# A change to a kernel

A Trainium2 kernel in Tile. Each change is traced through the code before it is run; then its result is given, and at the end why.

## The inputs

From the reference program:

~~~python
D_MODEL = 1024
BATCH = 1
SEQ = 2048
DEPTH = 2
GRID_W = 64
CTX_LEN = 256
N_MIXERS = 2
RMS_EPS = 1e-6
RW_HEAD = 64
RW_WIDTH = D_MODEL
RW_HEADS = RW_WIDTH // RW_HEAD
W_LORA = 64
A_LORA = 64
RW_IN_COLS = 4 * RW_WIDTH + 2 * (W_LORA + A_LORA)
RW_MIX_COLS = 3 * RW_WIDTH + 2 * (W_LORA + A_LORA)
GN_EPS = 64e-5
DA_HEADS = 8
DA_HEAD = 64
DA_VHEAD = 2 * DA_HEAD
DA_QW = DA_HEADS * 2 * DA_HEAD
DA_VW = DA_HEADS * DA_VHEAD
DA_GW = DA_VW
DA_IN_COLS = 2 * DA_QW + DA_VW + DA_GW
SUBLN_EPS = 1e-5
ROPE_THETA = 10000.0
ROPE_FREQS = DA_HEAD // 4
Q_BLOCK = 128
N_A = (DEPTH + 1) // 2
N_B = DEPTH // 2
kernel_name = "hybrid_rwkv7_diffattn_prefix_flow_block"
_drawn_inputs = setup_inputs
def setup_inputs(seed: int = 0) -> dict:
    key = jax.random.key(seed)
    ks = jax.random.split(key, 26)
    f32 = jnp.float32
    nrm = lambda k, shape, s: jax.random.normal(k, shape, f32) * s
    D = D_MODEL
    return {
        "x": nrm(ks[0], (BATCH, SEQ, D), 1.0),
        "c": nrm(ks[1], (BATCH, D), 1.0),
        "ctx": nrm(ks[2], (BATCH, CTX_LEN, D), 1.0),
        "c_ctx": nrm(ks[3], (D,), 1.0),
        "ada_w": nrm(ks[4], (DEPTH, D, 3 * D), 0.5 * D ** -0.5),
        "ada_b": nrm(ks[5], (DEPTH, 3 * D), 0.02),
        "norm_g": 1.0 + nrm(ks[6], (DEPTH, D), 0.02),
        "rw_in": nrm(ks[7], (N_A, D, RW_IN_COLS), D ** -0.5),
        "rw_mu": jax.random.uniform(ks[8], (N_A, RW_MIX_COLS), f32),
        "rw_w0": jax.random.uniform(ks[9], (N_A, 2, RW_WIDTH), f32, minval=-6.0, maxval=-1.0),
        "rw_w2": nrm(ks[10], (N_A, 2, W_LORA, RW_WIDTH), 0.1 * W_LORA ** -0.5),
        "rw_a0": nrm(ks[11], (N_A, 2, RW_WIDTH), 0.1),
        "rw_a2": nrm(ks[12], (N_A, 2, A_LORA, RW_WIDTH), 0.1 * A_LORA ** -0.5),
        "rw_kk": 0.85 + nrm(ks[13], (N_A, RW_WIDTH), 0.05),
        "rw_ka": 1.0 + nrm(ks[14], (N_A, RW_WIDTH), 0.05),
        "rw_rk": nrm(ks[15], (N_A, RW_HEADS, RW_HEAD), 0.1),
        "rw_gn_g": 1.0 + nrm(ks[16], (N_A, RW_WIDTH), 0.02),
        "rw_gn_b": nrm(ks[17], (N_A, RW_WIDTH), 0.02),
        "rw_out": nrm(ks[18], (N_A, RW_WIDTH, D), RW_WIDTH ** -0.5),
        "da_in": nrm(ks[19], (N_B, D, DA_IN_COLS), D ** -0.5),
        "da_qn": 1.0 + nrm(ks[20], (N_B, DA_HEAD), 0.02),
        "da_kn": 1.0 + nrm(ks[21], (N_B, DA_HEAD), 0.02),
        "da_lam": nrm(ks[22], (N_B, 4, DA_HEAD), 0.1),
        "da_subln": 1.0 + nrm(ks[23], (N_B, DA_VHEAD), 0.02),
        "da_out": nrm(ks[24], (N_B, DA_VW, D), DA_VW ** -0.5),
    }
def setup_inputs(seed=0):
    import zlib
    import numpy as np
    out = dict(_drawn_inputs(seed))
    spreads = {}
    factors = {'norm_g': 6.375,
     'rw_w2': 63.92,
     'rw_a0': 7.344,
     'rw_a2': 7.547,
     'rw_gn_g': 64.0,
     'rw_gn_b': 64.0,
     'da_qn': 56.609,
     'da_kn': 64.0,
     'da_lam': 8.0,
     'da_subln': 64.0,
     'rw_kk': 8.0}
    for name, (base, spread) in spreads.items():
        noise = np.random.default_rng([zlib.crc32(name.encode()), seed]).standard_normal(out[name].shape)
        drawn = base * np.exp(spread * noise) if base else spread * noise
        out[name] = jnp.asarray(drawn.astype(out[name].dtype))
    for name, factor in factors.items():
        out[name] = (out[name] * factor).astype(out[name].dtype)
    return out
~~~

## The kernel

This version passes the check below. Parts that the changes do not touch are left out, as marked.

~~~python
import itertools
import math
from contextlib import ExitStack, contextmanager
import numpy as np
import concourse.bass as bass
import concourse.tile as tile
from concourse import mybir
from concourse.masks import make_identity
F32 = mybir.dt.float32
F32R = mybir.dt.float32r
I32 = mybir.dt.int32
AF = mybir.ActivationFunctionType
ALU = mybir.AluOpType
AX = mybir.AxisListType
PSUM = bass.MemoryType.PSUM
DRAM = bass.MemoryType.DRAM
D = 1024
NCTX = 256
NLAT = 2048
T = NCTX + NLAT
KT = 8
CH = 64
NCH = T // CH
NPAIR = 8
# ... lines 25 to 27 left out
def bcast(ap, dim, n):
    ap = ap.unsqueeze(dim)
    shape = list(ap.shape)
    shape[dim] = n
    return ap.broadcast_to(shape)
# ... lines 33 to 35 left out
def in_order(k, *engines):
# ... lines 37 to 39 left out
    last = {}
    for ins in k.nc.cur_bb.bb.instructions[start:]:
        if ins.engine in engines:
            if ins.engine in last:
                k.tc.add_manual_dep(
# ... lines 45 to 71 left out
    k.nc.vector.tensor_tensor(dst_l, ps, dst_h.bitcast(F32), op=ALU.subtract)
# ... lines 73 to 76 left out
def setup(k, st):
    nc, tc, I = k.nc, k.tc, k.I
    con = st.enter_context(tc.tile_pool(name="con", bufs=1))
# ... lines 80 to 83 left out
    with tc.tile_pool(name="p0", bufs=1) as p0, tc.tile_pool(name="p0w", bufs=3) as p0w, \
            tc.tile_pool(name="p0ps", bufs=2, space=PSUM) as pps:
        vecs = []
        for tag, lst in (("va", VEC_A), ("vb", VEC_B)):
            rows = p0.tile([128, 128], F32, name=f"rows_{tag}")
            nc.vector.memset(rows, 0.0)
            at = 0
# ... lines 91 to 98 left out
            ps = pps.tile([128, 512], F32, name="ps")
# ... lines 100 to 102 left out
            at = 0
# ... lines 104 to 110 left out
        for j, nm in enumerate((("c", 0), ("c_ctx", None))):
# ... lines 112 to 123 left out
        for c0 in range(lo, hi, width):
# ... lines 125 to 139 left out
    ps = bank()
# ... lines 141 to 155 left out
def norm_rows(k, pool, x, junk):
# ... lines 157 to 160 left out
    rs = rsqrt(k, pool, ss, 1, "nm")
    nc.vector.tensor_scalar(x, x, rs, None, op0=ALU.mult)
def flip_mod(k, layer, which, psum, xn, h, share):
    for half in range(2):
# ... lines 165 to 168 left out
    ps = psum()
# ... lines 170 to 180 left out
GROUPS = (
# ... lines 182 to 189 left out
def phase1(k):
    nc, tc, I, S = k.nc, k.tc, k.I, k.S
    vec = k.vec
    with ExitStack() as st:
# ... lines 194 to 234 left out
        bank = lambda pool, name: lambda: pool.tile([128, 512], F32, name=name)
        mmb, msb, uqb = bank(mm, "mmps"), bank(ms, "msps"), bank(uq, "uqps")
        v3 = lambda t: t.rearrange("p (a b) -> p a b", b=64)
# ... lines 238 to 249 left out
        with tc.tile_pool(name="p1a", bufs=3) as wa, tc.tile_pool(name="p1f", bufs=7) as xf:
            first = [prepare(i, xf, 4) for i in range(7)]
            acc = [uqb()]
            for j, _ in enumerate(modulation(k, 0, 0, 4, 4, lambda: wa.tile([128, 2048], F32, name="ada"), acc,
# ... lines 254 to 264 left out
        tiles = {i: prepare(i, xp, 0) for i in range(7, T // 128)}
# ... lines 266 to 278 left out
        columns = iter([c for _ in GROUPS for c in [4 * D, 4 * D + 128] +
                        [q * D + p * 128 for p in range(NPAIR) for q in (1, 0, 2, 3)]])
# ... lines 281 to 289 left out
        def project(col):
            at, wH, wL = ready.pop()
            assert at == col
            weights()
            acc = [mmb() for _ in blocks]
            for kt in range(KT):
                for wt, ht, last in ((wH, hH, False), (wH, hL, False), (wL, hH, True)):
                    for a, (b0, b1) in zip(acc, blocks):
                        nc.tensor.matmul(a[:, :b1 - b0], wt[:, kt, :], ht[:, kt, b0:b1],
                                         start=(kt == 0 and wt is wH and ht is hH), stop=(kt == KT - 1 and last))
            return acc
        def shifted(acc, mi, name, bufs=None):
            U = up.tile([128, 772], F32, name="U")
            for a, (b0, b1) in zip(acc, blocks):
                nc.scalar.copy(U[:, b0:b1], a[:, :b1 - b0])
            m = up.tile([128, 768], F32, name=name, bufs=bufs)
            at = 0
            for c0, _, n in segs:
                sl = slice(at, at + n)
                nc.gpsimd.tensor_tensor(m[:, sl], U[:, c0 - 1:c0 - 1 + n], U[:, c0 + 1:c0 + 1 + n], op=ALU.add)
                nc.scalar.activation(U[:, c0:c0 + n], U[:, c0:c0 + n], AF.Copy, scale=omu[:, mi:mi + 1])
                nc.vector.scalar_tensor_tensor(m[:, sl], m[:, sl], hmu[:, mi:mi + 1], U[:, c0:c0 + n],
                                               op0=ALU.mult, op1=ALU.add)
                at += n
            return m
        def streams(d, g, p, pc, thw, tha, kk, km, rm, uks):
            nc.gpsimd.tensor_scalar(thw, thw, -HALF_DECAY, -HALF_DECAY, op0=ALU.mult, op1=ALU.add)
            cum, mk = (thw, smask[:, :768]) if d == 0 else (thw[:, ::-1], smask[:, 768:0:-1])
            nc.vector.tensor_tensor_scan(cum, mk, cum, 0.0, ALU.mult, ALU.add)
            E1 = E1s[d]
            c3 = v3(thw)
            incl = E1[:, :, 1:65] if d == 0 else E1[:, :, 0:64]
            excl = E1[:, :, 0:64] if d == 0 else E1[:, :, 1:65]
            nc.scalar.activation(incl, c3, AF.Exp)
            E2 = up.tile([128, 12, 64], F32, name="E2", bufs=1)
            nc.scalar.activation(E2, c3, AF.Exp, scale=-1.0)
# ... lines 326 to 333 stand in the diff
            uks.append(uk)
            nc.vector.tensor_tensor(BK[:, :, 1 - d, :], v3(uk), E2, op=ALU.mult)
            nc.vector.scalar_tensor_tensor(E2, v3(tha), 1.0, E2, op0=ALU.add, op1=ALU.mult)
            nc.vector.scalar_tensor_tensor(BK[:, :, d, :], E2, 0.5, v3(kk), op0=ALU.mult, op1=ALU.mult)
            for t, nm in ((QR, "qr"), (BK, "bk")):
                yield lambda queue, t=t, nm=nm: queue.dma_start(
                    out=S[nm][d, 12 * g:12 * g + 12, :, p].rearrange("n c s t -> c n (s t)"),
                    in_=t.rearrange("c n s t -> c n (s t)"))
        w2s = []
        def lora_weights(p):
            cs = slice(p * 128, (p + 1) * 128)
            w2 = wp.tile([128, 4, 128], F32, name="w2r", bufs=1)
            for j, (nm, d) in enumerate((("rw_w2", 0), ("rw_w2", 1), ("rw_a2", 0), ("rw_a2", 1))):
                for half in range(2):
                    nc.sync.dma_start(out=w2[half * 64:half * 64 + 64, j, :], in_=I[nm][0, d, :, cs])
            w2H = wp.tile([128, 4, 128], F32R, name="w2H", bufs=1)
            w2L = wp.tile([128, 4, 128], F32R, name="w2L", bufs=1)
            split_evac(k, w2H, w2L, w2)
            w2s.append((w2H, w2L))
        gates, vtok = [None, None], None
        def bonus(p, pc, uks, rm, vm, gs, segs, out):
            nc.vector.tensor_tensor(uks[0], uks[0], uks[1], op=ALU.add)
            nc.vector.scalar_tensor_tensor(uks[0], rm, rkv[:, pc], uks[0], op0=ALU.mult, op1=ALU.mult)
            yield
            bv = vm
            for b in range(2):
                ps = msb()
                bs = slice(384 * b, 384 * b + 384)
# ... lines 362 to 365 left out
            at = 0
            for c0, t0, n in segs:
                sl = slice(at, at + n)
                nc.vector.scalar_tensor_tensor(bv[:, sl], bv[:, sl], hgb[:, pc], sg[:, c0:c0 + n],
# ... lines 370 to 375 left out
        for g in range(len(GROUPS)):
            ew, _, _, segs = GROUPS[g]
# ... lines 378 to 386 left out
            for j, nm in enumerate(("w", "a")):
# ... lines 388 to 394 left out
                for d in range(2):
                    s = sp.tile([128, 768], F32R, name=f"st_{nm}{d}")
                    me, other = (slice(0, 64), slice(64, 128)) if d == 0 else (slice(64, 128), slice(0, 64))
# ... lines 398 to 400 left out
            def lora_out(d, j, w2H, w2L, p):
                nm, bias = (("w", hw0), ("a", ha0))[j]
# ... lines 403 to 412 left out
            for p in range(NPAIR):
# ... lines 414 to 425 left out
                rm = shifted(acc, p, "rm")
# ... lines 427 to 438 left out
                kk = up.tile([128, 768], F32, name="kk", bufs=1)
# ... lines 440 to 453 left out
                def by_token(vtok):
# ... lines 455 to 463 left out
                    if p % 2 == 1:
                        for a in range(2):
                            c0 = a * 512 + (p - 1) * 64
# ... lines 467 to 469 left out
                def second():
                    tha.append(lora_out(1, 1, w2H, w2L, p))
                    if p + 1 < NPAIR:
                        lora_weights(p + 1)
                    stores = list(streams(1, g, p, pc, thw[1], tha[1], kk, km, rm, uks))
                    late = stores[1:] if end else []
                    for store in stores[:len(stores) - len(late)]:
                        store(nc.sync)
                    return late
                if end:
                    by_token(vtok)
                    late = second()
                    pending = bonus(p, pc, uks, rm, vm, gs, segs, out)
                    next(pending)
                    next(pending)
                gacc = project(3 * D + p * 128)
                sg = up.tile([128, 772], F32, name="sg", bufs=1)
                for a, (b0, b1) in zip(gacc, blocks):
                    nc.scalar.activation(sg[:, b0:b1], a[:, :b1 - b0], AF.Tanh, scale=0.5)
                    nc.vector.scalar_tensor_tensor(sg[:, b0:b1], sg[:, b0:b1], 1.0, a[:, :b1 - b0],
                                                   op0=ALU.add, op1=ALU.mult)
                gates[p % 2] = sg
                if not end:
                    vtok = by_token(vtok)
                if p < len(nxt):
                    next(tiles[nxt[p]])
                if not end:
                    second()
                    pending = bonus(p, pc, uks, rm, vm, gs, segs, out)
                    next(pending)
        for _ in pending:
            pass
        for store in late:
            store(nc.scalar)
# ... lines 504 to 606 stand in the diff
            yield
            nc.vector.transpose(Dg[LO].rearrange(ji), N[LO])
            yield
# ... lines 610 to 632 stand in the diff
                    nc.tensor.matmul(ps[e, h], Tt[m, c], U[m, c, uc], start=(h == 0), stop=True, skip_group_check=True)
# ... lines 634 to 797 stand in the diff
    for k0 in range(0, KT, kts):
        raw = raw_pool.tile([128, kts, n], F32, name="wraw")
        k.nc.sync.dma_start(out=raw, in_=src[k0 * 128:(k0 + kts) * 128].rearrange("(a p) c -> p a c", p=128))
        split_evac(k, dst_h[:, k0:k0 + kts], dst_l[:, k0:k0 + kts], raw)
def matmul_split(k, ps, sH, sL, mH, mL, k0=0, k1=KT):
    for kt in range(k0, k1):
        for s, m, last in ((sH, mH, False), (sH, mL, False), (sL, mH, True)):
            k.nc.tensor.matmul(ps, s(kt), m(kt), start=(kt == 0 and s is sH and m is mH),
                               stop=(kt == KT - 1 and last))
READ = "B A A H M0 M1 A G N B R R M2 R N A M3 B N N"
def readout(k):
    nc, tc, S = k.nc, k.tc, k.S
    with ExitStack() as st:
        pool = lambda name, bufs, **kw: st.enter_context(tc.tile_pool(name=name, bufs=bufs, **kw))
        small = pool("p3z", 2)
        op = pool("p3o", 2)
        sp = pool("p3s", 2)
        xp = pool("p3x", 3)
        yp = pool("p3y", 2)
        gp = pool("p3g", 2)
        wps = [pool(f"p3w{half}", 1) for half in range(2)]
        hp = pool("p3h", 2)
        mm = pool("p3mm", 4, space=PSUM)
        tp = pool("p3t", 4, space=PSUM)
        mmb = lambda: mm.tile([128, 512], F32, name="mmps")
        tpb = lambda: tp.tile([128, 512], F32, name="tps")
        flat = lambda t: t.rearrange("p a b -> p (a b)")
        ab = lambda t: t.rearrange("p (a b) v -> p a b v", a=2)
        gates = k.gates
        wH, wL = ([wps[half].tile([128, KT, 512], F32R, name=name) for half in range(2)] for name in ("woH", "woL"))
        def rows(i, first):
            ts = slice(128 * i, 128 * i + 128)
            of = op.tile([128, 16, 64], F32, name="of")
            ob = op.tile([128, 16, 64], F32, name="ob")
            sgg = gp.tile([128, NPAIR, 128], F32, name="sgg")
            bv = gp.tile([128, NPAIR, 128], F32, name="bv")
# ... lines 834 to 854 left out
            for half in range(2):
                hs = slice(4 * half, 4 * half + 4)
# ... lines 857 to 866 left out
        def product(i, yH, yL):
# ... lines 868 to 870 left out
            def products():
                for half in range(2):
                    ps = mmb()
                    for k0 in range(0, KT, 4):
                        matmul_split(k, ps, lambda kt: yH[:, kt], lambda kt: yL[:, kt], lambda kt: wH[half][:, kt],
                                     lambda kt: wL[half][:, kt], k0, k0 + 4)
                        yield ps
# ... lines 878 to 897 left out
        N = T // 128
# ... lines 899 to 910 left out
        def split(q):
            for j, raw in enumerate(raws.pop(q)):
                at = slice(4 * j, 4 * j + 4)
# ... lines 914 to 916 left out
        step = lambda g: next(g, None)
# ... lines 918 to 942 left out
        none = iter(())
        norms, last = none, None
        with in_order(k, *engines):
            for j in range(N + 1):
# ... lines 947 to 950 left out
                if j < N:
                    products, sums, following = product(order[j], *y)
                else:
                    products, following = none, none
# ... lines 955 to 972 left out
                norms, last = following, lambda sums=sums, ps=ps: sums(1, ps[1])
# ... lines 974 to 977 left out
def in_weights(k, pool, ready, n):
    if n % 2 == 0:
        ready.append([pool.tile([128, KT, 512], F32R, name=name) for name in ("wH", "wL")])
# ... lines 981 to 989 left out
def rope_tables():
    rows = np.repeat(np.arange(NLAT // 64), 64).astype(np.float32)
    cols = np.tile(np.arange(64), NLAT // 64).astype(np.float32)
    inv = (np.float32(10000.0) ** (-np.arange(16, dtype=np.float32) / np.float32(16))).astype(np.float32)
# ... lines 994 to 999 left out
def project1(k):
    nc, tc, I, S = k.nc, k.tc, k.I, k.S
    with ExitStack() as st:
# ... lines 1003 to 1006 left out
        rp = pool("p4t", 1)
# ... lines 1008 to 1010 left out
        for j, nm in enumerate(("da_qn", "da_kn")):
# ... lines 1012 to 1107 left out
QTL = NLAT // 128
# ... lines 1109 to 1113 left out
    nc, tc, I, S = k.nc, k.tc, k.I, k.S
# ... lines 1115 to 1117 left out
        rp = pool("p5r", 2)
        kp = pool("p5k", 2)
        qp = pool("p5q", 3)
        pp = pool("p5p", 2)
# ... lines 1122 to 1124 left out
        sc = pool("p5sc", 1, space=PSUM)
        tp = pool("p5t", 2, space=PSUM)
# ... lines 1127 to 1136 left out
        one = cp.tile([128, 1], F32, name="one")
# ... lines 1138 to 1191 left out
        tiles = {}
        def scores(n, c, between):
            h, t = divmod(n, QTL)
            qh, ql = queries[n]
            cs = slice(128 * c, 128 * c + 128)
            if c == 0:
                tiles[n] = [pp.tile([128, T], F32, name="p0", bufs=3), pp.tile([128, T], F32, name="p1")]
            m = None
            for g, (g0, g1) in enumerate(zip(GROUP, GROUP[1:])):
                s = sc.tile([128, -(-(g1 - g0) // 512) * 512], F32, name=f"sc{g}")
                for b0 in range(g0, g1, 512):
                    b1 = min(b0 + 512, g1)
                    ks = heads[h].ks[c][:, b0:b1]
                    nc.tensor.matmul(s[:, b0 - g0:b1 - g0], qh[:, cs], ks, start=True, stop=False)
                    nc.tensor.matmul(s[:, b0 - g0:b1 - g0], ql[:, cs], ks, start=False, stop=True)
                least = sp.tile([128, 1], F32, name=f"m{c}{g}")
                nc.vector.tensor_scalar(tiles[n][c][:, g0:g1], s[:, :g1 - g0], -1.0, m, op0=ALU.mult, op1=ALU.min,
                                        accum_out=least)
                m = least
                if g in between:
                    between[g]()
            return m
# ... lines 1214 to 1226 left out
        def values(n):
            h, t = divmod(n, QTL)
            H = heads[h]
            P0 = tiles.pop(n)[0]
            acc = pv.tile([128, 128], F32, name="pv")
            at = {}
            def transpose(b, eng):
                b0, b1 = BANKS[b]
                ps = tp.tile([128, 512], F32, name="tps")
                for c in range(b0, b1, 128):
                    nc.tensor.transpose(ps[:, c - b0:c - b0 + 128], P0[:, c:c + 128], k.ident)
                at[b] = ap.tile([128, 512], F32, name="at", bufs=4)
                (eng.copy if eng is nc.scalar else eng.tensor_copy)(at[b][:, :b1 - b0], ps[:, :b1 - b0])
            def product(b):
                b0, b1 = BANKS[b]
                for c in range(b0, b1, 128):
                    nc.tensor.matmul(acc, at[b][:, c - b0:c - b0 + 128], H.v[:, c // 128], start=(c == 0),
                                     stop=(c == T - 128))
            def close():
                nc.vector.tensor_copy(H.o[:, t], acc)
            def square():
                sq = sp.tile([128, 128], F32, name="sq", bufs=1)
                nc.scalar.activation(sq, H.o[:, t], AF.Square, accum_out=H.ss[:, t:t + 1])
            return transpose, product, close, square
# ... lines 1251 to 1273 left out
        N = nh * QTL
        load_head(0)
        for _ in keys(0):
            pass
        qs = [query(n) for n in range(N)]
        for _ in qs[0]:
            pass
        for _ in qs[1]:
# ... lines 1282 to 1285 left out
        none = iter(())
# ... lines 1287 to 1346 left out
    nc, tc, S = k.nc, k.tc, k.S
# ... lines 1348 to 1351 left out
        mp = pool("p6m", 1)
# ... lines 1353 to 1355 left out
        tp = pool("p6t", 3, space=PSUM)
# ... lines 1357 to 1374 left out
        def products(group, n, before):
            for half in range(2):
                cs = slice(512 * half, 512 * half + 512)
                acc = [mm.tile([128, 512], F32, name="mmps") for _ in group]
                w = D // n
                for c in range(0, 512, w):
                    before((512 * half + c) // w)
                    qs = slice(512 * half + c, 512 * half + c + w)
                    for ps, (i, (x, yH, yL)) in zip(acc, group):
                        matmul_split(k, ps[:, c:c + w], lambda kt: yH[:, kt], lambda kt: yL[:, kt],
                                     lambda kt: wH[:, kt, qs], lambda kt: wL[:, kt, qs])
                for ps, (i, (x, yH, yL)) in zip(acc, group):
                    t = sp.tile([128, 512], F32, name="gated")
                    nc.vector.tensor_tensor(t, ps, gate[:, cs], op=ALU.mult)
                    nc.vector.tensor_tensor(x[:, cs], x[:, cs], t, op=ALU.add)
            for i, (x, yH, yL) in group:
                nc.sync.dma_start(out=k.out[128 * i:128 * i + 128], in_=x)
# ... lines 1392 to 1395 left out
        first = [(i, rows(i)) for i in range(4)]
# ... lines 1397 to 1401 left out
SCRATCH = {
# ... lines 1403 to 1417 left out
def block(tc, ins, out):
    with ExitStack() as st:
        k = Ctx()
        k.nc, k.tc, k.I, k.out = tc.nc, tc, ins, out
        dram = st.enter_context(tc.tile_pool(name="scratch", bufs=1, space=DRAM))
        k.S = {name: dram.tile(shape, F32, name=f"s_{name}") for name, shape in SCRATCH.items()}
        setup(k, st)
        k.dec = k.con.tile([128, 2, NCH, NPAIR], F32, name="dec")
# ... lines 1426 to 1451 left out
~~~

## The check

Each version is built for the chip and then run in the instruction-level simulator with its race detector on. The run must end, and the outputs must be finite and agree with the reference within bounds. A version can fail by a data race, a semaphore race, a deadlock, NaN or inf, wrong values, a read of memory that it has not written, or a refusal by the build. The simulator fills memory that was never written with NaN and refuses most reads of bytes that still belong to an earlier tile. Tile gives a tile its slot at its first write; tiles of one tag take their slots in the order in which the code first writes them, while other ready work may be reordered; a deadlock over slots is found when the kernel is built.

## Change 1, to the kernel above

~~~diff
--- before.py
+++ after.py
@@ -326,8 +326,8 @@
             nc.vector.tensor_copy(k.dec[:, d, 12 * g:12 * g + 12, p], E1[:, :, 64] if d == 0 else E1[:, :, 0])
             QR = up.tile([128, 12, 2, 64], F32, name="QR")
             BK = up.tile([128, 12, 2, 64], F32, name="BK")
-            nc.vector.tensor_tensor(QR[:, :, d, :], v3(kk), excl, op=ALU.mult)
-            nc.vector.tensor_tensor(QR[:, :, 1 - d, :], v3(rm), incl, op=ALU.mult)
+            nc.vector.tensor_tensor(QR[:, :, 0, :], v3(kk), excl, op=ALU.mult)
+            nc.vector.tensor_tensor(QR[:, :, 1, :], v3(rm), incl, op=ALU.mult)
             uk = up.tile([128, 768], F32, name="uk")
             nc.scalar.activation(uk, tha, AF.Identity, scale=hka[:, pc], bias=oka[:, pc])
             nc.vector.tensor_tensor(uk, uk, km, op=ALU.mult)
@@ -504,103 +504,96 @@
 ORDER = (list(range(NCH)), list(range(NCTX // CH - 1, -1, -1)) + list(range(NCH - 1, NCTX // CH - 1, -1)))
 def causal_masks(k, pool):
     nc = k.nc
-    mk = pool.tile([128, 2, 2, 64], F32, name="causal")
+    mk = pool.tile([128, 2, 64], F32, name="causalK")
+    mp = pool.tile([128, 1, 64], F32, name="causalP")
     nc.vector.memset(mk, 1.0)
-    for d in range(2):
-        for slot in range(2):
-            strict = slot == d
-            for half in range(2):
-                v = mk[half * 64:half * 64 + 64, d, slot]
-                step = 1 if d == 0 else -1
-                nc.gpsimd.affine_select(out=v, in_=v, pattern=[[step, 64]], base=-1 if strict else 0,
-                                        channel_multiplier=-step, compare_op=ALU.is_ge, fill=0.0)
-    return mk
-MAIN = "ubgjugbcgujgc"
-TAIL = (7, 12)
-FILL = (1, 4, 7, 9)
+    nc.vector.memset(mp, 1.0)
+    for half in range(2):
+        for v, d, strict in ((mk[:, 0], 1 - half, True), (mk[:, 1], 1 - half, False), (mp[:, 0], half, False)):
+            v = v[half * 64:half * 64 + 64]
+            step = 1 if d == 0 else -1
+            nc.gpsimd.affine_select(out=v, in_=v, pattern=[[step, 64]], base=-1 if strict else 0,
+                                    channel_multiplier=-step, compare_op=ALU.is_ge, fill=0.0)
+    return mk, mp
+LEAD = 5
 def phase2(k):
     nc, tc, S = k.nc, k.tc, k.S
     ident = k.ident
     LO, HI = slice(0, 64), slice(64, 128)
-    LEAD = 9
+    half = (LO, HI)
+    other = (HI, LO)
     with ExitStack() as st:
         pool = lambda name, bufs, **kw: st.enter_context(tc.tile_pool(name=name, bufs=bufs, **kw))
-        c0 = pool("p2z", 1)
         cx = pool("p2x", 1)
-        cb = pool("p2b", 1)
-        ca = pool("p2a", 1)
         ip = pool("p2i", 1)
-        pb = pool("p2pb", LEAD // 2 + 2)
-        c2 = [pool(f"p2c{i}", 1) for i in range(3, LEAD + 2)]
-        kp = pool("p2k", 2)
-        rp = pool("p2r", 3)
-        rs = pool("p2rs", 2)
-        sc = pool("p2sc", 3, space=PSUM)
-        xo = pool("p2xo", 2, space=PSUM)
-        ch = pool("p2ch", 3, space=PSUM)
-        Xs = [cx.tile([128, 16, 64], F32, name=f"X{d}") for d in range(2)]
+        qp = pool("p2q", 2 * (LEAD + 1))
+        kp = pool("p2k", LEAD)
+        pp = pool("p2p", LEAD)
+        bp = pool("p2b", 3)
+        tp = pool("p2t", 2)
+        bt = pool("p2bt", 1)
+        rp = pool("p2r", 2)
+        sc = pool("p2sc", 2, space=PSUM)
+        xo = pool("p2xo", 1, space=PSUM)
+        ch = pool("p2ch", 2, space=PSUM)
         Tt = cx.tile([128, 32, 32], F32, name="Tt")
-        brow = (LO, HI)
-        krow = (HI, LO)
+        Dg = cx.tile([128, 32, 32], F32, name="Dg")
+        U = cx.tile([128, 32, 64], F32, name="U")
+        St = cx.tile([128, 2, NPAIR, 64], F32, name="St")
         f2 = lambda ap: ap.rearrange("p a b -> p (a b)")
         ji = "p i j -> p j i"
         wide = [128, NPAIR, 2, 64]
-        space = lambda pool, name: pool.tile(wide, F32, name=name)
-        BAs, BBs, LAs, LBs = ([space(c0, f"{name}0")] for name in ("BA", "BB", "LA", "LB"))
-        for i in range(1, LEAD + 1):
-            for ring, name in ((LAs, "LA"), (LBs, "LB"), (BAs, "BA"), (BBs, "BB")):
-                if i == 1 or ring is LAs or ring is LBs:
-                    ring.append(space(c2[i - 3] if i > 2 else cb if i == 1 and name[0] == "L" else ca, f"{name}{i}"))
-        Dg = c2[-1].tile([128, 32, 32], F32, name="Dg")
-        U = c2[-1].tile([128, 32, 64], F32, name="U")
-        def load(s):
-            d, n = s % 2, ORDER[s % 2][s // 2]
-            LA, LB = LAs[s % (LEAD + 1)], LBs[s % (LEAD + 1)]
-            BA, BB = BAs[s % 2], BBs[s % 2]
-            for t, nm, rows in ((BA, "bk", LO), (LA, "qr", LO), (BB, "bk", HI), (LB, "qr", HI)):
-                nc.sync.dma_start(out=t[rows], in_=S[nm][d, n, rows])
-            return LA, LB, BA, BB
-        def scores(d, par, loaded, A32, E, Pb):
-            LA, LB, BA, BB = loaded
-            yield LA, LB, Pb
-            br, kr = brow[d], krow[d]
-            for ab in range(2):
-                L, B = ((LA, BA), (LB, BB))[ab]
-                for q in range(2):
-                    ps = sc.tile([128, 4, 2, 64], F32, name="scps")
-                    for j in range(4):
-                        p = 4 * q + j
-                        nc.tensor.matmul(f2(ps[:, j]), f2(B[:, p]), f2(L[:, p]), start=(j == 0), stop=True,
-                                         skip_group_check=True)
-                    prs = slice(4 * q, 4 * q + 4)
-                    h0 = 8 * ab + 4 * q
-                    c0 = 16 * par + h0
-                    for blk in range(2):
-                        r = slice(br.start + 32 * blk, br.start + 32 * blk + 32)
-                        nc.scalar.copy(A32[r, :, c0:c0 + 4].rearrange("p t c -> p c t"),
-                                       ps[r, :, d, 32 * blk:32 * blk + 32])
-                    e, ec = (slice(0, 32), slice(32, 64)) if d == 0 else (slice(96, 128), slice(0, 32))
-                    nc.scalar.copy(E[e, c0:c0 + 4, :], ps[e, :, d, ec])
-                    nc.vector.tensor_tensor(L[krow[ab], prs], ps[kr], bcast(mk[kr, d], 1, 4), op=ALU.mult)
-                    nc.vector.tensor_tensor(Pb[br, h0:h0 + 4], ps[br, :, 1 - d], bcast(mk[br, d, 1 - d], 1, 4),
-                                            op=ALU.mult)
+        nch = getattr(k, "nchunk", NCH)
+        def load(pool, name, nm, d, i):
+            t = pool.tile(wide, F32, name=name)
+            nc.sync.dma_start(out=t, in_=S[nm][d, ORDER[d][i]])
+            return t
+        def values(i):
+            RS = []
+            for d in range(2):
+                t = rp.tile([128, 16, 64], F32, name=f"RS{d}")
+                n = ORDER[d][i]
+                nc.sync.dma_start(out=t[other[d]], in_=S["v"][64 * n:64 * n + 64].rearrange("t (h v) -> t h v", v=64))
+                RS.append(t)
+            return RS
+        def products(q, BK, QR, key):
+            out = [sc.tile([128, 4, 2, 64], F32, name="scps") for _ in range(2)]
+            for j in range(4):
+                for d in range(2):
+                    for ab in range(2):
+                        rows, p = half[ab], 4 * q + j
+                        nc.tensor.matmul(f2(out[ab][(other if key else half)[d], j]), BK[d][rows, p, 1 - d if key else d],
+                                         f2(QR[d][rows, p]), start=(j == 0), stop=True, skip_group_check=True)
+            return out
+        def scores_k(q, BK, QR, KS):
+            for ab, ps in enumerate(products(q, BK, QR, True)):
+                h0 = 8 * ab + 4 * q
+                nc.vector.tensor_tensor(KS[:, h0:h0 + 4], ps, bcast(mk, 1, 4), op=ALU.mult)
+        def scores_b(q, BK, QR, A, Pb, par):
+            for ab, ps in enumerate(products(q, BK, QR, False)):
+                h0 = 8 * ab + 4 * q
+                nc.scalar.copy(A[:, 16 * par + h0:16 * par + h0 + 4], ps[:, :, 0])
+                nc.vector.tensor_tensor(Pb[:, h0:h0 + 4], ps[:, :, 1], bcast(mp[:, 0], 1, 4), op=ALU.mult)
+        lanes = lambda g: slice(32 * g, 32 * g + 32)
+        def invert(A, eng):
+            N = ip.tile([128, 32, 32], F32, name="N", bufs=2)
+            for g in range(4):
+                c0 = 32 * (g % 2)
+                out = N[lanes(g)] if g < 2 else N[lanes(g)].rearrange(ji)
+                nc.vector.transpose(out, A[lanes(g), :, c0:c0 + 32].rearrange("p c t -> p t c"))
+                if g < 3:
                     yield
-        def invert(A32, eng):
-            N = ip.tile([128, 32, 32], F32, name="N", bufs=2)
-            nc.vector.transpose(N[LO], A32[LO])
-            nc.vector.transpose(N[HI].rearrange(ji), A32[HI])
             nc.gpsimd.affine_select(out=N, in_=N, pattern=[[1, 32], [-1, 32]], base=-1, channel_multiplier=0,
                                     compare_op=ALU.is_ge, fill=0.0)
-            yield N
             for m in range(1, 31):
                 t = ip.tile([128, 31 - m, m], F32, name="rank1")
                 eng.tensor_tensor(t, bcast(N[:, m + 1:32, m], 2, m), bcast(N[:, m, 0:m], 1, 31 - m), op=ALU.mult)
                 eng.tensor_tensor(N[:, m + 1:32, 0:m], N[:, m + 1:32, 0:m], t, op=ALU.subtract)
-                if m % 2 == 0:
+                if eng is nc.vector and m % 5 == 0:
                     yield
             nc.gpsimd.memset(N.rearrange("p i j -> p (i j)")[:, 0:1024:33], -1.0)
+            yield N
         def unpack(N):
-            lanes = lambda g: slice(32 * g, 32 * g + 32)
             nc.vector.transpose(Tt[lanes(0)].rearrange(ji), N[lanes(0)].rearrange(ji))
             yield
             nc.vector.transpose(Tt[lanes(3)].rearrange(ji), N[lanes(3)])
@@ -610,23 +603,24 @@
             nc.vector.transpose(Dg[HI].rearrange(ji), N[HI].rearrange(ji))
             yield
         parts = ((slice(0, 32), slice(32, 64), slice(32, 64)), (slice(96, 128), slice(64, 96), slice(0, 32)))
-        def join_rows(E, par):
+        joint = lambda: (sc if more else ch).tile([128, 16, 32], F32, name="scps" if more else "chps")
+        def join_rows(A, par):
             cs = slice(16 * par, 16 * par + 16)
-            ps = ch.tile([128, 16, 32], F32, name="chps")
+            ps = joint()
             for h in range(16):
                 c = 16 * par + h
                 for e, m, uc in parts:
-                    nc.tensor.matmul(ps[m, h], E[e, c], Tt[e, c], start=(h == 0), stop=True, skip_group_check=True)
+                    nc.tensor.matmul(ps[m, h], A[e, c, uc], Tt[e, c], start=(h == 0), stop=True, skip_group_check=True)
             for e, m, uc in parts:
                 nc.scalar.copy(Tt[m, cs], ps[m])
         def join(par):
             cs = slice(16 * par, 16 * par + 16)
             for g in range(4):
-                r = slice(32 * g, 32 * g + 32)
+                r = lanes(g)
                 nc.vector.tensor_scalar(U[r, cs, 32 * (g % 2):32 * (g % 2) + 32], Dg[r, cs], -1.0, None,
                                         op0=ALU.mult)
             yield
-            ps = ch.tile([128, 16, 32], F32, name="chps")
+            ps = joint()
             for h in range(16):
                 c = 16 * par + h
                 for e, m, uc in parts:
@@ -634,164 +628,181 @@
             for e, m, uc in parts:
                 nc.scalar.copy(U[e, cs, uc], ps[e])
             yield
-        def load_keys(q):
-            d, n = q % 2, ORDER[q % 2][q // 2]
-            t = kp.tile(wide, F32, name="BK")
-            nc.sync.dma_start(out=t, in_=S["bk"][d, n])
-            return t
-        def new_rx(i, d):
-            RX = rp.tile([128, 16, 64], F32, name="RX")
-            n = ORDER[d][i]
-            rows = S["v"][64 * n:64 * n + 64].rearrange("t (h v) -> t h v", v=64)
-            nc.sync.dma_start(out=RX[HI, 0:8], in_=rows[:, 0:8])
-            nc.sync.dma_start(out=RX[LO, 8:16], in_=rows[:, 8:16])
-            return RX
-        def turned(BK, KB):
-            for q in range(2):
-                ps = sc.tile([128, 4, 128], F32, name="scps")
+        def turned(d, BK, KB):
+            out = [ch.tile([128, 4, 128], F32, name="chps") for _ in range(2)]
+            for q, ps in enumerate(out):
                 for j in range(4):
                     nc.tensor.transpose(ps[:, j], f2(BK[:, 4 * q + j]), ident)
                 nc.scalar.copy(KB[:, 4 * q:4 * q + 4], ps.rearrange("p j (a c) -> p j a c", a=2))
-                yield
-        def chain(i, d, par, prep, KB):
-            n = ORDER[d][i]
-            LA, LB, Pb = prep
-            br, kr = brow[d], krow[d]
-            RXi = RX[d]
+        def chain(i, QR, KS, Pb, RS, KB):
             last = i + 1 == NCH
-            RS = rs.tile([128, 16, 64], F32, name="RS")
-            nc.sync.dma_start(out=RS[kr], in_=S["v"][64 * n:64 * n + 64].rearrange("t (h v) -> t h v", v=64))
-            if not last:
-                RX[d] = new_rx(i + 1, d)
-            RXn = RX[d]
-            px = []
-            for ab in range(2):
-                ps = xo.tile([128, 8, 64], F32, name="xops")
-                px.append(ps)
-                L = (LA, LB)[ab]
-                for p in range(8):
-                    for rows, slot in ((br, d), (kr, 1 - d)):
-                        nc.tensor.matmul(ps[rows, p], L[:, p, slot], RXi[:, 8 * ab + p], start=(p == 0), stop=False,
-                                         skip_group_check=True)
-                nc.scalar.copy(Xs[d][br, 8 * ab:8 * ab + 8], ps[br])
-            yield
-            pa = ch.tile([128, 8, 64], F32, name="chps")
+            par = i % 2
+            px = [[xo.tile([128, 8, 64], F32, name=f"x{ab}{d}") for d in range(2)] for ab in range(2)]
             for p in range(8):
                 for ab in range(2):
-                    h = 8 * ab + p
-                    nc.tensor.matmul(pa[brow[ab], p], U[:, 16 * par + h], Xs[d][:, h], start=(p == 0), stop=True,
-                                     skip_group_check=True)
-            for ab in range(2):
-                nc.scalar.mul(RS[br, 8 * ab:8 * ab + 8], pa[brow[ab]], -1.0)
-            yield
-            pS = ch.tile([128, 8, 64], F32, name="chps")
-            if not last:
+                    for d in range(2):
+                        h = 8 * ab + p
+                        nc.tensor.matmul(px[ab][d][:, p], f2(KS[other[d], h]), RS[d][other[d], h], start=(p == 0),
+                                         stop=False, skip_group_check=True)
+            for d in range(2):
                 for p in range(8):
                     for ab in range(2):
-                        nc.tensor.matmul(pS[brow[ab], p], KB[:, p, ab], RS[:, 8 * ab + p], start=(p == 0), stop=True,
-                                         skip_group_check=True)
+                        nc.tensor.matmul(px[ab][d][:, p], f2(QR[d][half[ab], p]), St[half[ab], d, p], start=False,
+                                         stop=False, skip_group_check=True)
+                for ab in range(2):
+                    nc.scalar.copy(RS[d][half[d], 8 * ab:8 * ab + 8], px[ab][d][LO])
+            yield
+            pa = [ch.tile([128, 8, 64], F32, name="chps") for _ in range(2)]
             for ab in range(2):
                 for p in range(8):
-                    h = 8 * ab + p
-                    nc.tensor.matmul(px[ab][kr, p], Pb[br, h], RS[br, h], start=False, stop=True,
-                                     skip_group_check=True)
+                    for d in range(2):
+                        h = 8 * ab + p
+                        nc.tensor.matmul(pa[ab][half[d], p], U[half[d], 16 * par + h], RS[d][half[d], h], start=(p == 0),
+                                         stop=True, skip_group_check=True)
+            for d in range(2):
+                for ab in range(2):
+                    nc.scalar.mul(RS[d][half[d], 8 * ab:8 * ab + 8], pa[ab][half[d]], -1.0)
+            yield
+            if not last:
+                for d in range(2):
+                    ps = ch.tile([128, 8, 64], F32, name="chps")
+                    for p in range(8):
+                        for ab in range(2):
+                            nc.tensor.matmul(ps[half[ab], p], KB[d][:, p, ab], RS[d][:, 8 * ab + p], start=(p == 0),
+                                             stop=True, skip_group_check=True)
+                    nc.vector.tensor_tensor(St[:, d], ps, St[:, d], op=ALU.add)
+                    nc.vector.tensor_tensor(St[:, d], St[:, d], bcast(k.dec[:, d, ORDER[d][i]], 2, 64), op=ALU.mult)
+            yield
             for ab in range(2):
-                rows = brow[ab]
-                hs = slice(8 * ab, 8 * ab + 8)
-                if not last:
-                    nc.vector.tensor_tensor(RXi[rows, hs], pS[rows], RXi[rows, hs], op=ALU.add)
-                    nc.vector.tensor_tensor(RXn[rows, hs], RXi[rows, hs], bcast(k.dec[rows, d, n], 2, 64), op=ALU.mult)
-                nc.scalar.copy(RS[kr, hs], px[ab][kr])
-            (nc.sync if i + 4 < NCH else nc.scalar).dma_start(
-                out=S["o"][d, 64 * n:64 * n + 64].rearrange("t (h v) -> t h v", v=64), in_=RS[kr])
-            yield
-        nq = 2 * getattr(k, "nchunk", NCH)
-        prep, tiles, loaded, keys = {}, {}, {}, {}
-        none = inv = iter(())
+                for p in range(8):
+                    for d in range(2):
+                        h = 8 * ab + p
+                        nc.tensor.matmul(px[ab][d][HI, p], Pb[half[d], h], RS[d][half[d], h], start=False, stop=True,
+                                         skip_group_check=True)
+                for d in range(2):
+                    nc.scalar.copy(RS[d][other[d], 8 * ab:8 * ab + 8], px[ab][d][HI])
+            for d in range(2):
+                n = ORDER[d][i]
+                (nc.sync if i + 2 < NCH else nc.scalar).dma_start(
+                    out=S["o"][d, 64 * n:64 * n + 64].rearrange("t (h v) -> t h v", v=64), in_=RS[d][other[d]])
+            yield
         step = lambda g: next(g, None)
-        loaded[0], loaded[1] = load(0), load(1)
-        for i in range(LEAD + 1):
-            for t, rows in ((BAs, HI), (LAs, HI), (BBs, LO), (LBs, LO)):
-                if i < len(t):
-                    nc.gpsimd.memset(t[i][rows], 0.0)
-            if i == 0:
-                mk = causal_masks(k, ca)
-        RX = []
+        none = iter(())
+        mk, mp = causal_masks(k, cx)
+        QR, KS, Pb, BK, BT, RS, KB, A = {}, {}, {}, {}, {}, {}, {}, {}
         for d in range(2):
-            RX.append(new_rx(0, d))
-            nc.gpsimd.memset(RX[d][LO, 0:8], 0.0)
-            nc.gpsimd.memset(RX[d][HI, 8:16], 0.0)
+            BK[0, d], QR[0, d] = load(bp, "BK", "bk", d, 0), load(qp, "QR", "qr", d, 0)
+        nc.gpsimd.memset(St, 0.0)
         nc.gpsimd.memset(U[32:64, :, 0:32], 0.0)
         nc.gpsimd.memset(U[64:96, :, 32:64], 0.0)
-        for d in range(2):
-            nc.gpsimd.memset(Xs[d][krow[d]], 0.0)
-        late = None
-        turn = itertools.cycle((("BK", kp), ("RS", rs)))
+        both = lambda t, i: [t[i, d] for d in range(2)]
+        turn = itertools.cycle((("RS0", rp), ("RS1", rp)))
         def spare():
             name, pool = next(turn)
             return pool.tile([128, D], F32, name=name)
+        def free():
+            return bp.tile([128, D], F32, name="BK")
+        banks = itertools.cycle(f"x{ab}{d}" for ab in range(2) for d in range(2))
         def modulations(parts, space, pool, name):
-            bank = lambda: pool.tile([128, 512], F32, name=name)
+            bank = lambda: pool.tile([128, 512], F32, name=name())
             for layer, lo, hi in parts:
                 yield from modulation(k, layer, lo, hi, 2, space, {lo // 4: bank()}, lambda: space()[0:2, :512], bank)
-        at = (nq - LEAD) % (LEAD + 1)
-        done = itertools.cycle((BAs[0], BBs[0], LAs[at], LBs[at]))
-        free = lambda: next(done).rearrange("p a b c -> p (a b c)")
         mods = [none, none]
         if k.mod:
-            mods = [modulations(((0, 4, 6), (1, 4, 6)), spare, xo, "xops"),
-                    modulations(((1, 0, 4),), free, sc, "scps")]
+            mods = [modulations(((0, 4, 6), (1, 4, 6)), spare, xo, lambda: next(banks)),
+                    modulations(((1, 0, 4),), free, sc, lambda: "scps")]
+        inv0, unp, joins, N = none, none, [none, none], {}
+        def first(A):
+            for N[0] in invert(A, nc.vector):
+                yield
         with in_order(k, mybir.EngineType.PE, mybir.EngineType.DVE, mybir.EngineType.Activation, mybir.EngineType.Pool):
-            for q in range(-LEAD, nq):
-                s = q + LEAD
-                b = c = g = u = j = none
-                if 0 <= q + 1 < nq:
-                    keys[q + 1] = load_keys(q + 1)
-                if q >= 0:
-                    KB = kp.tile(wide, F32, name="KB")
-                    b = turned(keys.pop(q), KB)
-                    c = chain(q // 2, q % 2, q // 2 % 2, prep.pop(q), KB)
+            for m in range(nch + LEAD):
+                i, g = m - LEAD, m // 2
+                more = m < nch
+                par = m % 2
+                def turn_keys(d):
+                    if 0 <= i + 1 < nch:
+                        KB[i + 1, d] = bt.tile(wide, F32, name=f"KB{d}")
+                        turned(d, BT.pop((i + 1, d)), KB[i + 1, d])
+                    if 0 <= i + 2 < nch:
+                        BT[i + 2, d] = load(tp, "BT", "bk", d, i + 2)
+                def fill():
+                    if not more:
+                        step(mods[1])
+                    elif i < -1:
+                        step(mods[0])
+                        step(inv0)
+                c = none
+                if i == -1:
+                    for gen in (mods[0], inv0):
+                        for _ in gen:
+                            pass
+                if 0 <= i + 1 < nch:
+                    RS[i + 1] = values(i + 1)
+                if i >= 0:
+                    c = chain(i, both(QR, i), KS.pop(i), Pb.pop(i), RS.pop(i), both(KB, i))
+                    step(c)
+                    for d in range(2):
+                        del QR[i, d], KB[i, d]
+                if m + 1 < nch:
+                    for d in range(2):
+                        QR[m + 1, d] = load(qp, "QR", "qr", d, m + 1)
+                    BK[m + 1, 0] = load(bp, "BK", "bk", 0, m + 1)
+                group = (i + 1) // 2
+                even = i >= -1 and i % 2 == 1 and i + 1 < nch
+                odd = i >= 0 and i % 2 == 0
+                if even:
+                    unp = unpack(N.pop(group))
+                    joins = [join(0), join(1)]
+                if odd:
+                    step(joins[0])
+                if more:
+                    KS[m] = kp.tile([128, 16, 2, 64], F32, name="KS")
+                    scores_k(0, both(BK, m), both(QR, m), KS[m])
+                fill()
+                if even:
+                    step(unp)
                 step(c)
-                more = q >= -2 and q - q % 4 + 4 < nq
-                if more and q % 4 == 3:
-                    for par in range(2):
-                        join_rows(tiles[q // 4 + 1][1], par)
-                    j, late = join(0), join(1)
-                if more and q % 4 == 2:
-                    unp = unpack(tiles[q // 4 + 1][2])
-                    u = none if q < 0 else unp
-                if more and q % 4 == 3:
-                    u = unp
-                if q >= 0 and q % 4 == 0:
-                    j = late
-                if s < nq:
-                    if s % 4 == 0:
-                        tiles[s // 4] = [ip.tile([128, 32, 32], F32, name="A32", bufs=1),
-                                         ip.tile([128, 32, 32], F32, name="E", bufs=2), None]
-                    A32, E, _ = tiles[s // 4]
-                    if s % 2 == 0:
-                        Pb = pb.tile([128, 16, 64], F32, name="Pb")
-                    g = scores(s % 2, s // 2 % 2, loaded.pop(s), A32, E, Pb)
-                    prep[s] = step(g)
-                who = {"u": u, "j": j, "b": b, "c": c, "g": g}
-                for at, name in enumerate(MAIN):
-                    step(who[name])
-                    if name == "g":
-                        step(inv)
-                    if s >= nq and at in TAIL:
-                        step(mods[1])
-                    if -5 <= q < 0 and at in FILL:
-                        step(mods[0])
-                if q == -2:
-                    for who in (inv, inv, unp, unp, unp):
-                        step(who)
-                if 1 <= s < nq - 1:
-                    loaded[s + 1] = load(s + 1)
-                if s < nq and s % 4 == 3:
-                    inv = invert(A32, nc.vector if s < 4 else nc.gpsimd)
-                    tiles[s // 4][2] = step(inv)
-                    if s >= 4:
-                        for _ in inv:
+                if more:
+                    scores_k(1, both(BK, m), both(QR, m), KS[m])
+                fill()
+                if even:
+                    step(unp)
+                step(c)
+                fill()
+                step(c)
+                fill()
+                if even:
+                    for w in range(2):
+                        join_rows(A[group], w)
+                    A.pop(group)
+                if odd:
+                    step(joins[1])
+                    step(joins[1])
+                if more:
+                    if par == 0:
+                        A[g] = ip.tile([128, 32, 64], F32, name="A", bufs=2)
+                    Pb[m] = pp.tile([128, 16, 64], F32, name="Pb")
+                    scores_b(0, both(BK, m), both(QR, m), A[g], Pb[m], par)
+                if even:
+                    step(unp)
+                turn_keys(0)
+                fill()
+                if more:
+                    scores_b(1, both(BK, m), both(QR, m), A[g], Pb[m], par)
+                    for d in range(2):
+                        del BK[m, d]
+                if m + 1 < nch:
+                    BK[m + 1, 1] = load(bp, "BK", "bk", 1, m + 1)
+                if even:
+                    step(unp)
+                    step(joins[0])
+                turn_keys(1)
+                if more and par == 1:
+                    if g == 0:
+                        inv0 = first(A[0])
+                    else:
+                        for N[g] in invert(A[g], nc.gpsimd):
                             pass
 def split_weights(k, raw_pool, dst_h, dst_l, src, kts=4):
     n = src.shape[1]
~~~

### Trace

1. Hunks, in order.
- `streams`: `QR` slot 0 is now kk·excl (q) and slot 1 rm·incl (r) for both d. `BK` keeps k in slot d, b in slot 1-d.
- `causal_masks`: `mk` [128,2,64], `mp` [128,1,64].
- Pools: SBUF `qp` 12, `kp` 5, `pp` 5, `bp` 3, `tp` 2, `bt` 1, `rp` 2; PSUM `sc` 2, `xo` 1, `ch` 2. New tiles `St`, `Dg`, `U` in `cx`.
- `load`, `values`, `products`, `scores_k`, `scores_b`, `invert`: both directions share one tile.
- `joint`; `join_rows` reads `A[e, c, uc]`.
- `turned`, `chain`: four banks `x{ab}{d}`, state `St`.
- Main loop over m = 0..40, i = m-5.

2. PSUM. `scps` is 512 fp32, one bank, 2 slots; four `x` tags, 1 slot each; `chps` 2 slots. Total 8 banks of 8. It fits.

3. SBUF per partition, KiB: `cx` Tt 4, Dg 4, U 8, St 4, masks under 1; `ip` N 8, rank1 under 1, A 16; QR 48; KS 40; Pb 20; BK 12; BT 8; KB 8; RS 16. About 198, plus `con`, of which `dec` is 2.25 and the rest is left out. The removed version: BA/BB 16, LA/LB 80, Pb 24, Xs 8, Tt/Dg/U 16, ip 8+4+16+1, kp 16, RX 12, RS 8, about 210. The new total is smaller by about 12.

4. Row-tile collisions. The Trainium skill, "PSUM — Partial Sum Buffer", states that TensorE writes from different row tiles into one bank and quadrant collide. The matmul groups of `products` and `chain`:
- `products`: rows `half[ab]`, bank `out[ab]`; one row tile per bank.
- `pa[ab][half[d], p]` from rows `half[d]`: both d share a bank, on disjoint quadrants (rows LO to partitions LO, HI to HI).
- `ps[half[ab], p]` from `KB[d][:, p, ab]`: K=128, a single row tile.
- `px[ab][d]`: three groups, taken in step 5.

5. `px[ab][d][:, p]` covers all 128 partitions. Group one, `f2(KS[other[d], h])`, uses rows `other[d]`. Group two follows directly, `f2(QR[d][half[ab], p])`, rows `half[ab]`, `start=False`, into the same bank.
- x00: HI then LO. x10: HI then HI. x01: LO then LO. x11: LO then HI.
So x00 and x11 change row tile. Issue order at the seam: group one ends p=7 with x00(HI), x01(LO), x10(HI), x11(LO); group two begins x00(LO, column block 0). Between the last HI write to x00 and the first LO write stand x01, x10, x11. The x10 matmul occupies rows HI after x00's, x11 occupies rows LO after x01, and the new x00 write needs rows LO after x11. The Trainium skill, "TensorE: Matmul & The Clock Gate", states matmuls start and end in program order, but tiles overlap with starts a few ns apart. End order does not show the HI write finished before the LO write starts; only array occupancy separates them. No semaphore lies between: same engine, and no reader of `px` comes before the `nc.scalar.copy` after group two. The printed lines hold no wait at this seam; at p=7 of group two, x00 accumulates from rows LO onto the columns written from rows HI. The suspicion stays open.

6. Group four, `px[ab][d][HI, p]` from `Pb[half[d], h]`: it reads `RS[d][half[d]]`, rewritten by `nc.scalar.mul` after `pa`, itself after the copies out of `px`. That chain orders it behind group two.

7. Written-bits. In `products`, `start=(j == 0)` fires once per d, on disjoint partition halves; later j overwrite cleared columns. In `px`, `start=(p == 0)` clears the full bank, p=1..7 overwrite, groups two and four add. Correct.

8. Values. `scores_b` takes `BK[d][rows, p, d]` onto `half[d]`. Step 1's naming needs checking: slot 1-d is uk·E2, with uk built from `km`, so slot 1-d is the key and slot d (from `kk`, `tha`) is b. Step 1 is corrected so. `key` then picks `1 - d`: keys land on `other[d]`, b on `half[d]`, consistent with `turned`, where row block d is b, meeting `RS[d][half[d]]`, and `other[d]` holds v.
Masks: partition half `h` of `mk` serves d=1-h, slot 0 strict, slot 1 inclusive; `mp` serves d=h, inclusive. These match the old `strict = slot == d`, with q in slot d. `px` LO is the q result, HI the r result; the copies take `[LO]` and `[HI]` accordingly. `invert` reads diagonal blocks at column `32 * (g % 2)`; `uc` equals the old `ec` for both parts. `U[half[d], 16 * par + h]` is a 64×64 block; the zero blocks `U[32:64, :, 0:32]` and `U[64:96, :, 32:64]` are memset.

9. First writes. `St` is memset. `RS[d][other[d]]` comes by DMA, `RS[d][half[d]]` by the copy before `pa`. `A[g]` gets c 0..15 at par 0 and 16..31 at par 1, before `invert`. `KB[0]` is turned at i=-1 from `BT[0]` loaded at i=-2.

10. `unpack` and `join` timing. At i=-1: two steps write `Tt` lanes 0 and 3, `join_rows` fills lanes 1 and 2, two more steps write `Dg`, then `step(joins[0])` writes `U[:, 0:16]`. At i=0 the first `step(c)` only touches `px`; `step(joins[0])` completes `U` before the `pa` step. `joins[1]` runs both steps at i=0, after chain i-1 read `U[16:32]`. At odd i the write of `U[0:16]` follows chain i-1. `inv0` yields 3+6+1 times; fills at m=2,3 give 10, and i=-1 drains it so `N[0]` exists.

11. Slots. QR at m: chunks m-5..m+1 would be 14, with 12 slots; the load of m+1 is written after `step(c)`, the last reader of `QR[i]`, leaving i+1..m live (10) plus 2. BK: `BK[m,0]`, `BK[m,1]`, `BK[m+1,0]` are 3; `BK[m+1,1]` loads after `scores_b(1)`. KS: `KS[i]` is last read in the first step, before `KS[m]` is written; 5 live. Pb: `Pb[i]` is read in the fourth step, before `scores_b`. RS: i and i+1, 2 slots; `spare` tiles are drained at i=-1 before `values(0)`. A: `join_rows` of group (m-4)/2 precedes `A[m/2]` at even m, so 2 suffice. N[g] is made at m=2g+1 (N[0] by the fills at m=2,3) and unpacked at m=2g+4; `N[g+2]` arrives at 2g+5. `chps` tiles are each read before two more are made. `mods[1]` holds `scps` only once `more` is false, when `joint` moves to `ch`. The body of `modulation` is left out.

12. Legality. `tensor_tensor(KS, ps, bcast(mk))` and the `St` update have one PSUM input and start at partition 0. Matmul operands share start partitions 0, 32, 64 or 96. GpSimd touches SBUF only.

13. Weighing. Values, first writes, space and slots close. The open item is step 5: x00 and x11 written from two row tiles with queue order only. Everywhere else the change gives each row tile its own bank or quadrant; here it relies on intervening matmuls. If that separation does not count as order, a bank conflict appears at i=0; otherwise the version passes. The forecast is a data race on the `px` banks, with a pass nearly as likely.

Verdict before the run: it fails with a data race (chance of passing: 44 in 100).

### Result

The version failed with a data race.

~~~text
PsumBankConflict: PSUM bank conflict (core 0): PE WRITE(x00_11944) and the earlier PE WRITE(x00_11944) both use PSUM bank 2, partitions 0-31, and nothing orders them: the earlier instruction is PE instruction #6415 and engine PE is only synchronized with PE instructions through #6362. PSUM collision: two Tensor Engine matmuls from different row tiles (stationary operands at SBUF partitions 64 and 0, tiling mode 64x128) write the same PSUM bank quadrant (partitions 0-127 and 0-127) without ordering. The PE array runs different row tiles of one tiling mode concurrently; on trn2 this is NRT error 1004 (PSUM_COLLISION) at 4 or more fp32 columns per matmul and silently wrong sums at 1-2 columns.
Prior Instruction I-11976 :  PE Matmult out=[dt.float32@x00_11944_set+448:[[512, 128], [1, 64]]] in=[dt.float32@RS0_11733_set+65984:[[1024, 64], [1, 64]], dt.float32@KS_11083_set+131968:[[2048, 64], [1, 128]]] start_tensor_calc=False stop_tensor_calc=False tile_size=(64, 128) tile_position=(64, 0) 
Current Instruction I-11980 :  PE Matmult out=[dt.float32@x00_11944_set:[[512, 128], [1, 64]]] in=[dt.float32@St_11055_set:[[1024, 64], [1, 64]], dt.float32@QR_11068_set:[[1024, 64], [1, 128]]] start_tensor_calc=False stop_tensor_calc=False tile_size=(64, 128) tile_position=(0, 0) 
~~~

## Trying a fix

Step 5 found this seam. I-11976 is its last x00 write, from rows HI at p=7 (offset 448), and I-11980 its first group-two x00 write, from rows LO. PE knows PE only through #6362, before #6415. A repair can make group two wait for group one in x00 and, by the same step, x11.

~~~diff
--- before.py
+++ after.py
@@ -645,4 +645,6 @@
                         nc.tensor.matmul(px[ab][d][:, p], f2(KS[other[d], h]), RS[d][other[d], h], start=(p == 0),
                                          stop=False, skip_group_check=True)
+            for d in range(2):
+                nc.scalar.copy(RS[d][half[d], 8 * d:8 * d + 8, 0:1], px[d][d][LO, :, 0:1])
             for d in range(2):
                 for p in range(8):
~~~

Each new copy reads one column of all eight blocks of x00 or x11, so it waits for group one, and every group-two write there waits for it. Its output lies in RS rows that the full copy overwrites before pa reads them, so no space or slot is added. The written-bits stay. Group four remains ordered through the later copies. The main risk is a second fault in the rewritten loop or in left-out code, which the race hid; a pass is more likely. Chance of passing: 77 in 100.

The patched version passed the check.

The run confirms that both seams are now ordered for the check; the patched version was not run on a chip. The patch cures the fault: each copy reads the bank after group one, and group two's writes wait for that copy. It gives up any overlap of the two groups at the seam. The `x11` copy was not tested alone.

## Why change 1 failed

The rule comes from the Trainium skill, "PSUM — Partial Sum Buffer": different row tiles may not write one bank quadrant at once, software must order them, and disjoint columns do not help. Before the change there was no such seam: each matmul of the first group into `px` took all 128 rows of `L` and summed the key part and the state part at once.

On a chip, such an overlap at 64 columns gives error 1004. Whether three intervening matmuls prevent the overlap is not run.

The trace in hindsight. Step 5 decided it: the bank, the row change and the three intervening matmuls hold. The result settles its open doubt for the check: queue order does not count as order between writes of different row tiles of one tiling mode to one PSUM bank quadrant. The message names only `x00`, whose seam comes first; the `x11` change, LO to HI, has the same form but was not reported on its own.

Step 1, "k in slot d, b in slot 1-d", is false: the key is in slot 1-d, as step 8 corrected.

Step 3, "ip 8+4+16+1", is false: `E` is two slots of 4 KiB, so 8+4+8+1 = 21. The listed old items total 201, or 202 with the mask. The saving against 198 is about 4, not "about 12".

Step 13, "Everywhere else the change gives each row tile its own bank or quadrant", is false: the `Pb` group writes `x10` from rows LO after group two wrote it from HI, and `x01` from HI after LO. Those changes are ordered through the chain of copies in step 6, which the patched version leaves in place.

Step 1, "both directions share one tile", is false for `load` and `values`, which make one tile per direction. Step 10, "only touches `px`", is false as worded: the first step of `chain` also copies into `RS`, which does not bear on `U`. Steps 6 and 7 call the third of the three `px` groups "four".

Steps 3 and 11 rested on left-out lines (`con`, `modulation`). The trace named no second fault, and the passing run shows none.

To carry over. When matmuls that take fewer than 128 rows write one PSUM bank, whether they accumulate or use disjoint columns, list the operand start partition of every write per bank and quadrant. Wherever it changes between matmuls of one tiling mode, require a semaphore-backed wait or an explicit drain, or give each row tile its own bank or quadrant; matmuls queued in between do not count as a wait.
